# A change to a kernel

A Trainium2 kernel in raw Bass. Each change is traced through the code before it is run; then its result is given, and at the end why.

## The inputs

From the reference program:

~~~python
D_MODEL = 1024
BATCH = 1
SEQ = 256
DEPTH = 2
N_MEM = 256
SSM_WIDTH = D_MODEL // 2
SSM_GROUP = 16
SSM_GROUPS = SSM_WIDTH // SSM_GROUP
SSM_STATE = 64
DT_MIN = 1e-3
DT_MAX = 1e-1
POOL_WIDTH = D_MODEL // 2
POOL_WINDOWS = (2, 4, 8, 16)
POOL_GROUP = POOL_WIDTH // len(POOL_WINDOWS)
IN_COLS = SSM_WIDTH + POOL_WIDTH + 2 * D_MODEL
N_XHEADS = 4
XHEAD_DIM = D_MODEL // N_XHEADS
D_FF_DENSE = ((8 * D_MODEL // 3 + 127) // 128) * 128
N_EXPERTS = 8
TOP_K = 2
D_FF_EXPERT = 7 * D_MODEL // 2
N_DENSE = (DEPTH + 1) // 2
N_MOE = DEPTH // 2
ALPHA = (2 * DEPTH) ** 0.25
BETA = (8 * DEPTH) ** -0.25
LN_EPS = 1e-5
kernel_name = 'hybrid_s5_pool_xattn_moe_deepnorm'
~~~

The reference program's inputs, by name, type and shape:

~~~text
x: float32 [1, 256, 1024]
mem: float32 [1, 256, 1024]
ln_mix_g: float32 [2, 1024]
ln_mix_b: float32 [2, 1024]
w_in: float32 [2, 1024, 3072]
ssm_a_re: float32 [2, 32, 64]
ssm_a_im: float32 [2, 32, 64]
ssm_log_dt: float32 [2, 32]
ssm_b_re: float32 [2, 32, 64, 16]
ssm_b_im: float32 [2, 32, 64, 16]
ssm_c_re: float32 [2, 32, 16, 64]
ssm_c_im: float32 [2, 32, 16, 64]
ssm_d: float32 [2, 512]
ssm_w_glu: float32 [2, 512, 512]
ssm_b_glu: float32 [2, 512]
w_ssm_up: float32 [2, 512, 1024]
pool_w: float32 [2, 4, 128, 128]
pool_scale: float32 [2, 512]
w_pool_up: float32 [2, 512, 1024]
w_out: float32 [2, 1024, 1024]
ln_xa_g: float32 [2, 1024]
ln_xa_b: float32 [2, 1024]
xa_wq: float32 [2, 1024, 1024]
xa_wk: float32 [2, 1024, 1024]
xa_wv: float32 [2, 1024, 1024]
xa_wo: float32 [2, 1024, 1024]
ln_ffn_g: float32 [2, 1024]
ln_ffn_b: float32 [2, 1024]
ffn_w1: float32 [1, 1024, 2816]
ffn_w3: float32 [1, 1024, 2816]
ffn_w2: float32 [1, 2816, 1024]
moe_router: float32 [1, 1024, 8]
moe_w1: float32 [1, 8, 1024, 3584]
moe_w3: float32 [1, 8, 1024, 3584]
moe_w2: float32 [1, 8, 3584, 1024]
~~~

## The kernel

This version passes the check below. Parts that the changes do not touch are left out, as marked.

~~~python
from contextlib import ExitStack
import concourse.bass as bass
from concourse import mybir
F32 = mybir.dt.float32
F32R = mybir.dt.float32r
I32 = mybir.dt.int32
ALU = mybir.AluOpType
ACT = mybir.ActivationFunctionType
AX_X = mybir.AxisListType.X
P = 128
D = 1024
T = 256
DEPTH = 2
KD = D // P
TT = T // P
SSM_W = 512
KS = SSM_W // P
GROUP_W = 16
STATE_TILES = 16
# ... lines 20 to 37 left out
def plan():
    units, gemms, uses = [], {}, [0, 0]
    def pair_only(name):
        gemms[name] = {"first": len(units), "end": len(units)}
        take_pair(gemms[name])
# ... lines 43 to 46 left out
    def gemm(name, weight, stack, row0, rows, col0, cols, paired=True):
        per = UNIT // cols * P
        g = {"first": len(units), "cols": cols, "k": UNIT // cols}
        for r in range(row0, row0 + rows, per):
            units.append((weight, stack, r, UNIT // cols, col0, cols))
        g["end"] = len(units)
        if paired:
            take_pair(g)
        gemms[name] = g
    def halves(stage, layer, weight, rows, which=(0, 1)):
        for c in which:
            gemm((stage, layer, c), weight, layer, 0, rows, 512 * c, 512)
# ... lines 59 to 68 stand in the diff
        gemm(("glu", l, 0), "ssm_w_glu", l, 0, SSM_W, 0, 512)
        if l:
            halves("pool_up", l, "w_pool_up", SSM_W, (1,))
        halves("ssm_up", l, "w_ssm_up", SSM_W)
        halves("out", l, "w_out", D)
        halves("k", l, "xa_wk", D, (1,))
        halves("q", l, "xa_wq", D)
        first = len(units)
        for h in range(HEADS):
            for c in range(2):
                units.append(("xa_wo", l, D // HEADS * h, 2, 512 * c, 512))
        for c in range(2):
            gemms[("o", l, c)] = {"first": first, "end": len(units) - 1 + c}
            take_pair(gemms[("o", l, c)])
        if l == 0:
            halves("v", 1, "xa_wv", D, (0,))
            for c, cols in enumerate(FF_CHUNKS):
                gemm(("ffn1", c), "ffn_w1", 0, 0, D, 512 * c, cols)
                gemm(("ffn3", c), "ffn_w3", 0, 0, D, 512 * c, cols)
# ... lines 88 to 93 left out
            halves("k", 1, "xa_wk", D, (0,))
    return units, gemms
# ... lines 96 to 119 left out
        self.engine, self.sem, self.n, self.turns = engine, sem, 0, 0
    def add(self, instruction):
        instruction.then_inc(self.sem, 1)
        self.n += 1
# ... lines 124 to 128 left out
def build_trunk(nc, a, out):
    units, gemms = plan()
# ... lines 131 to 133 left out
    NJ = len(moe_units)
# ... lines 135 to 145 left out
    with ctx:
        def sb(name, shape, dt=F32, stack=ctx):
            return stack.enter_context(nc.sbuf_tensor(name, shape, dt))
        def sem(name):
            return ctx.enter_context(nc.semaphore(name))
# ... lines 151 to 153 left out
        x_tok = sb("x_tok", [P, TT, D])
        xs = sb("xs", [P, 16, T], F32R)
        v_sb = sb("v_sb", [P, 2, D])
        k_sb = sb("k_sb", [P, KD, T])
        ln_gb = sb("ln_gb", [P, 2, D])
        ident = sb("ident", [P, P])
        iota8 = sb("iota8", [P, 8])
        tiny = sb("tiny", [P, 64])
        small = sb("small", [P, 3, DEPTH, KS])
        pool_w = sb("pool_w", [P, KS, P])
        inv_count = sb("inv_count", [P, KS, PAD])
# ... lines 165 to 175 left out
        u_sb = sb("u_sb", [P, KS, T], F32, mixer)
        u_pool = sb("u_pool", [P, KS, PAD + T], F32, mixer)
# ... lines 178 to 180 left out
        b_t = sb("b_t", [P, 2, KS, P], F32, mixer)
        c_t = sb("c_t", [P, 2, STATE_TILES * 32], F32, mixer)
        first = ExitStack()
        wave = sb("wave", [P, 4096], F32, first)
        first.close()
# ... lines 186 to 199 left out
        acc = sb("acc", [P, TT, D], F32, moe)
        xts = sb("xts", [P, 2, TT, D], F32R, moe)
# ... lines 202 to 208 left out
        y_sb = sb("y_sb", [P, D], F32, moe)
# ... lines 210 to 220 left out
        ps = ctx.enter_context(nc.psum_tensor("ps", [P, 8, 512], F32))
        raw_landed = [sem(f"raw_landed{i}") for i in range(RAW)]
        hi_ready, lo_ready, unit_used = sem("hi_ready"), sem("lo_ready"), sem("unit_used")
        pair_free = [sem("pair_free0"), sem("pair_free1")]
        x_in, mem_in, par_in = [sem("x_in0"), sem("x_in1")], sem("mem_in"), sem("par_in")
        small_in, bc_in = sem("small_in"), [sem("bc_in0"), sem("bc_in1")]
        xtok_in, poolw_in, ln_in, moe_in = sem("xtok_in"), [sem("poolw_in0"), sem("poolw_in1")], sem("ln_in"), sem("moe_in")
        xs_hi, xs_ready = sem("xs_hi"), sem("xs_ready")
        ms_hi, ms_ready = sem("ms_hi"), sem("ms_ready")
        dve_order, dve_tail, pool_order = sem("dve_order"), sem("dve_tail"), sem("pool_order")
# ... lines 231 to 237 stand in the diff
        y_linear, y_gelu, ys_hi, ys_ready = sem("y_linear"), sem("y_gelu"), sem("ys_hi"), sem("ys_ready")
        pooled, pool_mixed, pool_scaled = sem("pooled"), sem("pool_mixed"), sem("pool_scaled")
        pad_ready = sem("pad_ready")
        mx_ready = sem("mx_ready")
        ln_var, ln_rstd, ln_shift, ln_norm = sem("ln_var"), sem("ln_rstd"), sem("ln_shift"), sem("ln_norm")
        ln_done, xt_done, xt_hi, xt_ready = sem("ln_done"), sem("xt_done"), sem("xt_hi"), sem("xt_ready")
        score_done, score_max, prob_exp, prob_ready = sem("score_done"), sem("score_max"), sem("prob_exp"), sem("prob_ready")
# ... lines 245 to 257 left out
        def evacuated(engine, name):
            g = gemms[name]
            engine.wait_ge(pair_free[g["pair"]], g["use"] + 1)
        def gemm_ended(engine, name):
            engine.wait_ge(unit_used, gemms[name]["end"])
        def pair_of(name):
            return ps[:, 2 * gemms[name]["pair"]:2 * gemms[name]["pair"] + 2, :]
        def blocks(ap):
            return ap.rearrange("p b (h t) -> p (b h) t", t=T)
        def freed(instruction, name):
            instruction.then_inc(pair_free[gemms[name]["pair"]], 1)
# ... lines 269 to 287 left out
        SSM_SLOTS = STATE_TILES + 8
# ... lines 289 to 291 left out
        def ssm_units(l):
            return gemms[("in", l, 4)]["first"] if l == 0 else gemms[("in", l, 2)]["first"] - 2
        def discretise(engine, order, l, done):
# ... lines 295 to 300 left out
            for k, (x, y, op) in enumerate(((b_re, b_im, ALU.subtract), (b_im, b_re, ALU.add))):
# ... lines 302 to 307 left out
        def phase_table(engine, order, l, j0, j1, scratch, done, between):
# ... lines 309 to 318 left out
            for m in TABLE_STEPS:
# ... lines 320 to 329 left out
                order.add(tt(cos[:, :, m:2 * m], t1, t2, ALU.subtract))
                order.add(tt(sin[:, :, m:2 * m], t3, t4, ALU.add))
                order.link(tt(pc_, sq[0], sq[1], ALU.subtract))
# ... lines 333 to 337 left out
        def window_means(engine, order, l, g):
# ... lines 339 to 348 left out
            engine.tensor_tensor(u[:, PAD:], s[:, PAD:], u[:, PAD:], ALU.subtract).then_inc(pooled, 1)
            engine.wait_ge(pooled, KS * l + g + 1)
# ... lines 351 to 393 left out
        def _(act):
            split = [0]
            def split_hi(n):
# ... lines 397 to 399 left out
                nc.scalar.activation(w_hi[:, n % SPLIT, :], raw[:, n % RAW, :], ACT.Copy).then_inc(hi_ready, 1)
            def splits_to(n):
                while split[0] < min(n + LEAD, N0 + LEAD):
                    split_hi(split[0])
                    split[0] += 1
            for h in range(2):
                act.wait_ge(x_in[h], 16)
                nc.scalar.activation(xs[:, 4 * h:4 * h + 4, :], wave[:, 1024 * h:1024 * h + 1024].rearrange("p (k t) -> p k t", t=T),
                                     ACT.Copy).then_inc(xs_hi, 1)
                splits_to(1 - LEAD + h)
            splits_to(1)
            act.dma_start(wave[:, 2048:4096].rearrange("p (k t) -> p k t", t=T), a["mem_t"]).then_inc(mem_in, 16)
            act.dma_start(x_tok[:, :, :], a["x"].rearrange("(t p) d -> p t d", p=P)).then_inc(xtok_in, 16)
            splits_to(3)
            act.wait_ge(mem_in, 16)
            nc.scalar.activation(ms[:, 0:8, :], wave[:, 2048:4096].rearrange("p (k t) -> p k t", t=T),
# ... lines 416 to 421 stand in the diff
                freed(fn(pair_of(name)), name)
            def values(l, c):
                epilogue(("v", l, c), lambda p: nc.scalar.activation(v_sb[:, :, 512 * c:512 * c + 512], p, ACT.Copy))
            def keys(l, c):
                epilogue(("k", l, c), lambda p: nc.scalar.activation(k_sb[:, 4 * c:4 * c + 4, :], blocks(p), ACT.Copy))
            def hi_of_x(i, tiles=range(TT)):
                for t in tiles:
                    act.wait_ge(xt_done, TT * i + t + 1)
                    src = ps[:, 4 + 2 * t:6 + 2 * t, :].rearrange("p b (k t) -> p (b k) t", t=P)
                    nc.scalar.activation(xs[:, 0:8, t * P:(t + 1) * P], src, ACT.Copy).then_inc(xt_hi, 1)
            def normalise(i, tensor):
                for t in range(TT):
                    act.wait_ge(ln_shift, TT * i + t + 1)
                    nc.scalar.activation(tensor[:, t, :], tensor[:, t, :], ACT.Identity,
                                         scale=tiny[:, 4 * t + 2:4 * t + 3], bias=tiny[:, 4 * t + 3:4 * t + 4]
                                         ).then_inc(ln_norm, 1)
            for l in range(DEPTH):
                base = ssm_units(l)
                def copy_y(h):
                    splits_to(base + STATE_TILES // 2 * (h + 1) + Y_LAG)
                    act.wait_ge(y_used, STATE_TILES * l + STATE_TILES // 2 * (h + 1))
                    if h or l:
                        act.wait_ge(y_turned, 2 * l + h)
                    nc.scalar.activation(y_tok, ps[:, 6 + h, :].rearrange("p (t c) -> p t c", t=TT), ACT.Copy).then_inc(y_copied, 1)
                epilogue(("in", l, 0), lambda p: nc.scalar.activation(u_sb[:, :, :], blocks(p), ACT.Copy))
                def copy_b():
                    act.wait_ge(bt_done, l + 1)
                    nc.scalar.activation(b_t[:, :, :, :], ps[:, 4:6, :].rearrange("p r (j s) -> p r j s", s=P),
                                         ACT.Copy).then_inc(bt_ready, 1)
                if l:
                    copy_b()
                if l == 0:
                    act.wait_ge(pad_ready, 1)
                epilogue(("in", l, 1), lambda p: nc.scalar.activation(u_pool[:, :, PAD:PAD + T], blocks(p), ACT.Copy))
                for c in range(2, 6):
                    epilogue(("in", l, c), lambda p, c=c: nc.scalar.activation(
                        gates[:, 4 * (c - 2):4 * (c - 2) + 4, :], blocks(p), ACT.Sigmoid))
                    if l == 0 and c == 2:
# ... lines 460 to 479 stand in the diff
                    act.wait_ge(y_gelu, 2 * l + h + 1)
                    nc.scalar.activation(xs[:, 2 * h:2 * h + 2, :], y_v[:, 2 * h:2 * h + 2, :], ACT.Copy).then_inc(ys_hi, 1)
# ... lines 482 to 492 stand in the diff
                splits_to(gemms[("k", l, 1)]["end"] - 1)
                hi_of_x(3 * l, (0,))
                keys(l, 1)
                hi_of_x(3 * l, (1,))
                for c in range(2):
                    epilogue(("q", l, c), lambda p, c=c: nc.scalar.activation(
                        q_v[:, 4 * c:4 * c + 4, :], blocks(p), ACT.Copy, scale=1.0 / 16.0))
                def exponent(h):
                    act.wait_ge(score_max, HEADS * l + h + 1)
                    for t in range(TT):
                        last = nc.scalar.activation(probs[:, h % 2, t, :], ps[:, 4 + h % 2, T * t:T * t + T], ACT.Exp,
# ... lines 504 to 509 stand in the diff
                    n = HEADS * l + h
                    act.wait_ge(pt_done, n + 1)
                    nc.scalar.activation(probs_t[:, h % 2, :, :], ps[:, 6, :].rearrange("p (m t) -> p m t", t=T),
                                         ACT.Copy).then_inc(pt_ready, 1)
                    act.wait_ge(pv_done, n + 1)
                    nc.scalar.activation(xs[:, 2 * h:2 * h + 2, :], ps[:, 7, :].rearrange("p (b t) -> p b t", t=T),
                                         ACT.Copy).then_inc(at_hi, 1)
                    if h + 2 < HEADS:
                        exponent(h + 2)
                    splits_to(gemms[("o", l, 0)]["first"] + 2 * h + 1)
                splits_to(gemms[("o", l, 1)]["end"])
                normalise(3 * l + 1, x_tok)
                if l == 0:
                    splits_to(gemms[("v", 1, 0)]["end"] - 1)
                hi_of_x(3 * l + 1, (0,))
                if l == 0:
                    values(1, 0)
                hi_of_x(3 * l + 1, (1,))
                if l == 0:
                    for c, cols in enumerate(FF_CHUNKS):
                        name, f = ("ffn1", c), cols // P
                        splits_to(gemms[name]["end"])
# ... lines 532 to 534 left out
                        freed(nc.scalar.activation(sil_v[:, c % 2, 0:f, :], blocks(pair_of(name))[:, 0:f, :], ACT.Silu), name)
                    splits_to(gemms[("ffn2", len(FF_CHUNKS) - 1, 1)]["end"])
                    normalise(2, x_tok)
                    splits_to(gemms[("k", 1, 0)]["end"] - 1)
                    hi_of_x(2, (0,))
                    act.wait_ge(bb_ready, 2)
                    keys(1, 0)
                    hi_of_x(2, (1,))
            act.wait_ge(ln_done, 2 * 5)
            nc.scalar.activation(xts[:, 0, :, :], x_tok[:, :, :], ACT.Copy).then_inc(xts_hi, 1)
# ... lines 545 to 550 stand in the diff
                act.wait_ge(misc_filled, r + 1 + turn_)
                nc.scalar.activation(xe[:, buffer, i // 2, 4 * (i % 2):4 * (i % 2) + 4, :],
                                     ps[:, 6 + r % 2, :].rearrange("p (k s) -> p k s", s=P),
                                     ACT.Copy).then_inc(misc_free[r % 2], 1)
            for i in range(4):
                tokens_out(i, i, 0, 0)
            def job(j, h):
                filled = NR * j + (NR * h + FIRST)
                def through(n0, n1):
                    for i in range(n0 + LEAD, n1 + LEAD):
# ... lines 561 to 563 left out
                        nc.scalar.activation(w_hi[:, m % SPLIT, :], raw[:, m % RAW, :], ACT.Copy).then_inc(hi_ready, 1)
                for i, (kind, c) in enumerate(stages):
                    for n in range(4 * i, 4 * i + 4):
# ... lines 567 to 570 left out
                        for r in rounds_at.get(n + 1, ()):
                            what, q = rounds[r][:2]
                            bank = ps[:, 6 + r % 2, :]
                            if what == "turn":
                                act.wait_ge(misc_filled, filled + (r + 1))
                                nc.scalar.activation(het[:, q % 2, 0, :, :], bank.rearrange("p (k s) -> p k s", s=P),
                                                     ACT.Copy).then_inc(het_hi, 1)
                            elif what == "gates":
                                act.wait_ge(misc_filled, filled + (r + 1))
                                nc.scalar.activation(gsel_t[:, :, :], bank[:, 0:TT * P].rearrange("p (t s) -> p t s", s=P),
                                                     ACT.Copy).then_inc(misc_free[r % 2], 1)
# ... lines 582 to 584 left out
                nc.scalar.activation(y_sb[:, :], ps[:, 4:6, :].rearrange("p b c -> p (b c)"), ACT.Copy).then_inc(y_ready, 1)
# ... lines 586 to 595 left out
        def _(dve):
# ... lines 597 to 601 left out
            stt = nc.vector.scalar_tensor_tensor
            def split_lo(n, shift):
                dve.wait_ge(hi_ready, n + 1 + shift)
                tt(w_lo[:, n % SPLIT, :], raw[:, n % RAW, :], w_hi[:, n % SPLIT, :].bitcast(F32),
                   ALU.subtract).then_inc(lo_ready, 1)
            def splits_to(n):
                while split[0] < min(n + LEAD, N0 + LEAD):
                    split_lo(split[0], 0)
                    split[0] += 1
            def hi_lo(hi, lo, src, last_sem):
                link(nc.vector.tensor_copy(hi, src))
                tt(lo, src, hi.bitcast(F32), ALU.subtract).then_inc(last_sem, 1)
            def lo_of_input(src, dst, h, hi_sem, h_sem, done):
                dve.wait_ge(hi_sem, h_sem)
                tt(dst[:, 8 + h[0]:8 + h[1], :], src.rearrange("p (k t) -> p k t", t=T), dst[:, h[0]:h[1], :].bitcast(F32),
                   ALU.subtract).then_inc(done, 1)
            early = {8: lambda: lo_of_input(wave[:, 0:1024], xs, (0, 4), xs_hi, 1, xs_ready),
                     11: lambda: lo_of_input(wave[:, 1024:2048], xs, (4, 8), xs_hi, 2, xs_ready)}
            for n, at in enumerate((9, 12, 16, 22, 29, 36, 43, 50, 57, 64, 71, 78)):
                early[at] = lambda n=n: splits_to(n + 1 - LEAD)
# ... lines 622 to 631 left out
            def exp_exact(dst, x):
                link(ts(A, x, -170.0, 100.0, ALU.max, ALU.min))
                link(ts(B, A, 1.4426950408889634, MAGIC, ALU.mult, ALU.add))
                link(ts(B, B, MAGIC, None, ALU.subtract))
                link(stt(C, B, -0.693359375, A, ALU.mult, ALU.add))
                link(stt(C, B, 2.12194440e-4, C, ALU.mult, ALU.add))
                link(ts(E, C, 1.9875691500e-4, None, ALU.mult))
                for k in (1.3981999507e-3, 8.3334519073e-3, 4.1665795894e-2, 1.6666665459e-1, 5.0000001201e-1, 1.0):
                    link(stt(E, E, k, C, ALU.add, ALU.mult))
                link(ts(E, E, 1.0, None, ALU.add))
                link(ts(A, B, 0.5, MAGIC, ALU.mult, ALU.add))
                link(ts(A, A, MAGIC, None, ALU.subtract))
                link(tt(B, B, A, ALU.subtract))
# ... lines 645 to 653 left out
            link(ts(A, A, MAGIC, None, ALU.subtract))
            link(stt(TH, A, -6.28125, TH, ALU.mult, ALU.add))
            link(stt(TH, A, -1.9350051879882812e-3, TH, ALU.mult, ALU.add))
            link(stt(TH, A, -3.0199159819591886e-7, TH, ALU.mult, ALU.add))
# ... lines 658 to 661 left out
            link(stt(C, C, -1.6666654611e-1, B, ALU.add, ALU.mult))
            link(stt(SIN, C, 1.0, A, ALU.add, ALU.mult))
            link(ts(C, B, 2.443315711809948e-5, -1.388731625493765e-3, ALU.mult, ALU.add))
            link(tt(C, C, B, ALU.mult))
            link(stt(C, C, 4.166664568298827e-2, B, ALU.add, ALU.mult))
            link(stt(C, C, -0.5, B, ALU.add, ALU.mult))
            link(ts(COS, C, 1.0, None, ALU.add))
            for _ in range(2):
                link(tt(A, SIN, SIN, ALU.mult))
                link(stt(SIN, SIN, 2.0, COS, ALU.mult, ALU.mult))
# ... lines 672 to 674 left out
            link(ts(A, A, 1.0, None, ALU.subtract))
# ... lines 676 to 685 left out
            link(tt(E, E, F, ALU.subtract))
# ... lines 687 to 689 left out
            splits_to(9)
            dve.wait_ge(bc_in[0], 48)
            discretise(nc.vector, order, 0, bb_ready)
            splits_to(10)
# ... lines 694 to 696 left out
            tt(router_s[:, 1, :], router[:, :], router_s[:, 0, :].bitcast(F32), ALU.subtract).then_inc(router_ready, 1)
            splits_to(11)
            dve.wait_ge(bt_done, 1)
            after = {1: 11, 2: 12, 4: 12, 8: 13, 16: 14, 32: 15, 64: 16}
            phase_table(nc.vector, order, 0, 0, TABLE_DVE, [prod[:, 512 * i:512 * i + 512] for i in range(4)], table0_ready,
                        lambda m: splits_to(after[m]))
            def rotate(l, j):
# ... lines 704 to 710 left out
                if n >= 2:
                    dve.wait_ge(spun, n - 1)
# ... lines 713 to 720 left out
            def scan(l, q, half):
                w = wave_v[:, q % 2]
                dve.wait_ge(spun, STATE_TILES * l + 4 * q + 4)
                if True:
# ... lines 725 to 734 left out
                    if not half:
# ... lines 736 to 741 left out
                        link(tt(carry[:, 2, :], carry[:, 0, :], carry[:, 1, :], ALU.subtract))
                        link(tt(carry[:, 0, :], zi, c, ALU.mult))
                        link(tt(carry[:, 3, :], carry[:, 3, :], carry[:, 0, :], ALU.add))
            def layer_norm(i, sources, tensor, released=None, scaled=True):
                st = tiny[:, 32:56].rearrange("p (t h s) -> p t h s", t=TT, h=2)
                for half in range(2):
                    if scaled:
                        wait, bank, release = sources[half]
                        wait()
                        for t in range(TT):
                            xt = tensor[:, t, 512 * half:512 * half + 512]
                            last = stt(xt, xt, ALPHA, bank(t), ALU.mult, ALU.add)
# ... lines 754 to 757 left out
                    for t in range(TT):
# ... lines 759 to 762 left out
                        if half:
                            settle()
                            link(nc.vector.bn_aggr(tiny[:, 4 * t:4 * t + 2], st[:, t, :, :].rearrange("p h s -> p (h s)")))
                            ts(tiny[:, 8 + t:9 + t], tiny[:, 4 * t + 1:4 * t + 2], LN_EPS, None, ALU.add).then_inc(ln_var, 1)
                for t in range(TT):
                    dve.wait_ge(ln_rstd, TT * i + t + 1)
                    stt(tiny[:, 4 * t + 3:4 * t + 4], tiny[:, 4 * t:4 * t + 1], -1.0, tiny[:, 4 * t + 2:4 * t + 3],
# ... lines 770 to 777 left out
            def rest_and_filler(i, rest, filler):
                first_, end = gemms[filler]["first"], gemms[filler]["end"]
                rest(0)
                splits_to(first_ + 1)
                rest(1)
                splits_to(end - 1)
                lo_of_x(i, (0,))
                splits_to(end)
                lo_of_x(i, (1,))
            def paired_source(name, half_tokens):
                g = gemms[name]
                return (lambda: (splits_to(g["end"]), gemm_ended(dve, name)), lambda t: ps[:, 2 * g["pair"] + t, :], lambda ins: freed(ins, name))
            def lo_of_x(i, tiles=range(TT)):
                for t in tiles:
                    dve.wait_ge(xt_hi, TT * i + t + 1)
                    src = ps[:, 4 + 2 * t:6 + 2 * t, :].rearrange("p b (k t) -> p (b k) t", t=P)
                    tt(xs[:, 8:16, t * P:(t + 1) * P], src, xs[:, 0:8, t * P:(t + 1) * P].bitcast(F32),
                       ALU.subtract).then_inc(xt_ready, 1)
            for l in range(DEPTH):
                base = ssm_units(l)
                splits_to(base)
                if l == 0:
                    dve.wait_ge(table0_ready, 1)
                else:
                    dve.wait_ge(table_ready, 2)
                dve.wait_ge(bc_in[l], 48)
                ts(c_t[:, 1, :], c_t[:, 1, :], -1.0, None, ALU.mult).then_inc(c_ready, 1)
                def linear(h):
                    dve.wait_ge(y_turned, 2 * l + h + 1)
                    if h == 0:
                        evacuated(dve, ("in", l, 0))
                    for f in (2 * h, 2 * h + 1):
                        last = stt(y_v[:, f, :], u_sb[:, f, :], small[:, 0, l, f:f + 1], ps[:, 6 + h, T * (f % 2):T * (f % 2) + T],
# ... lines 811 to 814 left out
                def combine(j):
                    n = STATE_TILES * l + j
                    p = prod_v[:, j % 2]
                    dve.wait_ge(prod_ready, n + 1)
                    if n >= 2:
                        dve.wait_ge(y_used, n - 1)
                    add(tt(h_buf[j % 2][:, 0, :], p[:, 0, 0, :], p[:, 1, 1, :], ALU.subtract))
                    tt(h_buf[j % 2][:, 1, :], p[:, 0, 1, :], p[:, 1, 0, :], ALU.add).then_inc(h_ready, 1)
                def lo_of_y(h):
# ... lines 824 to 829 stand in the diff
                        dve.wait_ge(table_ready, 1)
                    if i % 4 < 2 and i >= 4:
                        scan(l, i // 4 - 1, i % 4)
# ... lines 833 to 847 stand in the diff
                        scan(l, STATE_TILES // 4 - 1, i % 4)
                    if i < STATE_TILES + H_LAG:
# ... lines 850 to 857 stand in the diff
                def gate_pool(c):
                    name = ("pool_up", l, c)
                    splits_to(gemms[name]["end"])
                    gemm_ended(dve, name)
                    g = gates[:, 8 + 4 * c:12 + 4 * c, :]
# ... lines 863 to 870 stand in the diff
                gate_pool(1)
                for c in range(2):
                    name = ("ssm_up", l, c)
                    splits_to(gemms[name]["end"])
                    gemm_ended(dve, name)
                    g = gates[:, 4 * c:4 * c + 4, :]
                    freed(tt(g, blocks(pair_of(name)), g, ALU.mult), name)
                    evacuated(dve, name)
                    evacuated(dve, ("pool_up", l, c))
# ... lines 880 to 883 left out
                rest = layer_norm(3 * l, [paired_source(("out", l, c), c) for c in range(2)], x_tok,
                                  [lambda c=c: evacuated(dve, ("out", l, c)) for c in range(2)])
                rest_and_filler(3 * l, rest, ("k", l, 1))
                splits_to(gemms[("q", l, 1)]["end"])
                def maximum(h):
                    n, o = HEADS * l + h, 4 * (h % 2)
                    dve.wait_ge(score_done, n + 1)
                    link(nc.vector.tensor_reduce(tiny[:, 56:58], ps[:, 4 + h % 2, :].rearrange("p (t m) -> p t m", t=TT), AX_X, ALU.max))
                    ts(tiny[:, 16 + o:18 + o], tiny[:, 56:58], -1.0, None, ALU.mult).then_inc(score_max, 1)
                    dve.wait_ge(score_max, n + 1)
                def divide(h):
                    n, o = HEADS * l + h, 4 * (h % 2)
                    dve.wait_ge(prob_exp, n + 1)
                    link(nc.vector.reciprocal(tiny[:, 58:60], tiny[:, 24 + o:26 + o]))
                    for t in range(TT):
                        last = ts(probs[:, h % 2, t, :], probs[:, h % 2, t, :], tiny[:, 58 + t:59 + t], None, ALU.mult)
# ... lines 900 to 906 left out
                for h in range(HEADS):
# ... lines 908 to 910 left out
                    tt(xs[:, 8 + 2 * h:10 + 2 * h, :], ps[:, 7, :].rearrange("p (b t) -> p b t", t=T),
                       xs[:, 2 * h:2 * h + 2, :].bitcast(F32), ALU.subtract).then_inc(at_ready, 1)
                    if h + 2 < HEADS:
                        maximum(h + 2)
                    splits_to(gemms[("o", l, 0)]["first"] + 2 * h + 1)
                rest = layer_norm(3 * l + 1, [paired_source(("o", l, c), c) for c in range(2)], x_tok,
                                  [lambda c=c: evacuated(dve, ("o", l, c)) for c in range(2)])
# ... lines 918 to 923 left out
                if l == 0:
                    for c, cols in enumerate(FF_CHUNKS):
                        name, f = ("ffn3", c), cols // P
                        splits_to(gemms[name]["end"])
                        gemm_ended(dve, name)
                        evacuated(dve, ("ffn1", c))
# ... lines 930 to 932 left out
                        freed(tt(h_, blocks(pair_of(name))[:, 0:f, :], h_, ALU.mult), name)
                        evacuated(dve, name)
                        hi_lo(hs[:, c % 2, 0, 0:f, :], hs[:, c % 2, 1, 0:f, :], h_, hs_ready)
                    last = ("ffn2", len(FF_CHUNKS) - 1, 1)
                    rest = layer_norm(2, [(lambda h=h: (splits_to(gemms[last]["end"] - 1 + h), gemm_ended(dve, ("ffn2", len(FF_CHUNKS) - 1, h))),
# ... lines 938 to 947 left out
            tt(xts[:, 1, :, :], x_tok[:, :, :], xts[:, 0, :, :].bitcast(F32), ALU.subtract).then_inc(xts_ready, 1)
# ... lines 949 to 961 left out
            link(stt(lg2, oh1, -1e30, lg, ALU.mult, ALU.add))
            best(lg2, m2, i2, oh2)
            tt(diff, m2, m1, ALU.subtract).then_inc(expo_in, 1)
# ... lines 965 to 972 left out
            link(tt(pos, incl, over_, ALU.subtract))
            link(ts(base_o, iota8[:, :], -128.0, 128.0 * (EXPERTS - 1), ALU.mult, ALU.add))
            link(stt(base_o, pos, 128.0, base_o, ALU.mult, ALU.add))
# ... lines 976 to 978 left out
            link(stt(dexp, per_expert(iota8[:, :]), 128.0, dexp, ALU.mult, ALU.add))
# ... lines 980 to 983 left out
            def select(t):
                link(ts(gsel2[:, t, :], iota[:, :], dest[:, 0, t:t + 1], None, ALU.is_equal))
                stt(sel[:, t, :], iota[:, :], dest[:, 1, t:t + 1], gsel2[:, t, :], ALU.is_equal, ALU.add).then_inc(sel_ready, 1)
# ... lines 987 to 994 left out
            for o in range(OVER_MAX):
                link(stt(sel_o, pos, float(o), over_, ALU.is_equal, ALU.mult))
# ... lines 997 to 1007 left out
            def job(j, steps):
                order.turns = steps * j
                for i, (kind, c) in enumerate(stages):
                    for n in range(4 * i, 4 * i + 4):
# ... lines 1012 to 1016 left out
                        for r in rounds_at.get(n + 1, ()):
# ... lines 1018 to 1020 left out
                            elif what == "turn":
                                dve.wait_ge(het_hi, q + 1 + FE_CHUNKS * j)
                                tt(het[:, q % 2, 1, :, :], ps[:, 6 + r % 2, :].rearrange("p (k s) -> p k s", s=P),
                                   het[:, q % 2, 0, :, :].bitcast(F32), ALU.subtract).then_inc(misc_free[r % 2], 1)
# ... lines 1025 to 1055 left out
        def _(pool):
            order = Order(pool, pool_order)
            def load_ln(i):
# ... lines 1059 to 1062 left out
                pool.dma_start(ln_gb[:, 0, :], a[g][l:l + 1, :].broadcast_to([P, D])).then_inc(ln_in, 16)
                pool.dma_start(ln_gb[:, 1, :], a[b][l:l + 1, :].broadcast_to([P, D])).then_inc(ln_in, 16)
            def deviation(i):
                for t in range(TT):
                    pool.wait_ge(ln_var, TT * i + t + 1)
                    nc.gpsimd.tensor_tensor(tiny[:, 4 * t + 2:4 * t + 3], tiny[:, 8 + t:9 + t], tiny[:, 60:61],
# ... lines 1069 to 1073 left out
            pool.dma_start(small[:, :, :, :], a["chan_par"]).then_inc(small_in, 16)
            pool.dma_start(ident[:, :], a["c_ident"]).then_inc(small_in, 16)
# ... lines 1076 to 1080 left out
            order.link(nc.gpsimd.memset(tiny[:, 60:61], -0.5))
            pool.wait_ge(prep_ready, 1)
            phase_table(nc.gpsimd, order, 0, TABLE_DVE, STATE_TILES, [v_sb[:, i // 2, 512 * (i % 2):512 * (i % 2) + 512] for i in range(4)], table_ready,
                        lambda m: None)
            for l in range(DEPTH):
# ... lines 1086 to 1089 left out
                for i in range(STATE_TILES + 5):
# ... lines 1091 to 1105 left out
                    if i < STATE_TILES:
# ... lines 1107 to 1110 left out
                        nc.gpsimd.tensor_tensor(w[:, 1, :], w[:, 1, :], r2[:, T:2 * T], ALU.subtract).then_inc(spun, 1)
                    if WINDOWS_AT <= i < WINDOWS_AT + KS:
                        if i == WINDOWS_AT:
                            evacuated(pool, ("in", l, 1))
                        window_means(nc.gpsimd, order, l, i - WINDOWS_AT)
                pool.wait_ge(y_turned, 2 * (l + 1))
                pool.wait_ge(pooled, KS * (l + 1))
# ... lines 1118 to 1122 left out
                if l == 0:
# ... lines 1124 to 1130 left out
                    phase_table(nc.gpsimd, order, 1, 0, STATE_TILES, [x[:, 1024 * i:1024 * i + 1024] for x, i in ((prod, 0), (prod, 1), (wave, 2), (wave, 3))], table_ready,
# ... lines 1132 to 1140 left out
        def _(pe):
# ... lines 1142 to 1145 left out
            def claim(name):
                g = gemms[name]
                if g["use"]:
                    pe.wait_ge(pair_free[g["pair"]], g["use"])
            def by_feature(name, hi, lo, hook=None):
                g = gemms[name]
                claim(name)
                out_ = blocks(pair_of(name))
                fs, k = g["cols"] // P, 0
                for n in range(g["first"], g["end"]):
                    wh, wl = take(n, g["cols"])
                    for i in range(g["k"]):
                        for f in range(fs):
                            w = wh[:, i, f * P:(f + 1) * P]
                            mm(out_[:, f, :], w, hi(k + i), start=(k + i == 0 and f % 2 == 0), stop=False, skip_group_check=True)
                            mm(out_[:, f, :], w, lo(k + i), start=False, stop=False, skip_group_check=True)
                    pe.wait_ge(lo_ready, n + 1)
                    for i in range(g["k"]):
                        for f in range(fs):
                            last = mm(out_[:, f, :], wl[:, i, f * P:(f + 1) * P], hi(k + i), start=False,
                                      stop=(n == g["end"] - 1 and i == g["k"] - 1), skip_group_check=True)
                    last.then_inc(unit_used, 1)
                    k += g["k"]
                    if hook:
                        hook(n)
# ... lines 1171 to 1183 left out
            def by_token(name, hi, lo, banks=None, first_=True, last_=True, hook=None):
                g = gemms[name]
                if banks is None:
                    claim(name)
                    banks = [2 * g["pair"] + t for t in range(TT)]
                for n in range(g["first"], g["end"]):
                    k = (n - g["first"]) * g["k"]
                    token_unit(n, g["cols"], banks, hi, lo, k, first_ and k == 0, last_ and n == g["end"] - 1)
                    if hook:
                        hook(n)
# ... lines 1194 to 1196 left out
            x_hl, mem_hl, mx_hl = pair(xs, 8), pair(ms, 8), pair(mx, 8)
            y_hl = pair(xs, 4)
            p_hl = (lambda k: xs[:, 8 + k, :], lambda k: xs[:, 12 + k, :])
            def turn_b(l):
                pe.wait_ge(bb_ready, l + 1)
                for r in range(2):
                    for q in range(KS):
                        last = nc.tensor.transpose(ps[:, 4 + r, q * P:(q + 1) * P], bb[:, r, q * P:(q + 1) * P], ident[:, :])
                last.then_inc(bt_done, 1)
            def ssm_step(l, i):
                if i == 0:
                    pe.wait_ge(bt_ready, l + 1)
                    evacuated(pe, ("in", l, 0))
# ... lines 1210 to 1231 left out
            def turn_first(i, filler):
                return lambda n: turn_x(i, (0,)) if n == gemms[filler]["end"] - 2 else None
            def turn_y(l, h):
                pe.wait_ge(y_copied, 2 * l + h + 1)
                for f in range(2):
                    for t in range(TT):
                        last = nc.tensor.transpose(ps[:, 6 + h, T * f + P * t:T * f + P * t + P], y_tok[:, t, f * P:(f + 1) * P], ident[:, :])
                last.then_inc(y_turned, 1)
            def turn_x(i, tiles=range(TT)):
                for t in tiles:
                    pe.wait_ge(ln_done, TT * i + t + 1)
                    for k in range(KD):
                        last = nc.tensor.transpose(ps[:, 4 + 2 * t + k // 4, P * (k % 4):P * (k % 4) + P],
                                                   x_tok[:, t, k * P:(k + 1) * P], ident[:, :])
# ... lines 1246 to 1250 left out
            for l in range(DEPTH):
                if l:
                    pe.wait_ge(xt_ready, TT * 3)
                by_feature(("in", l, 0), *x_hl, hook=None if l else second_half_of_x)
                if l == 0:
                    pe.wait_ge(small_in, 80)
                if l:
                    turn_b(l)
                base = ssm_units(l)
                step = lambda n: ssm_step(l, n - base) if n >= base else None
                for c in range(1, 6):
                    by_feature(("in", l, c), *x_hl, hook=step)
# ... lines 1263 to 1272 stand in the diff
                for g in range(KS):
# ... lines 1274 to 1279 stand in the diff
                    by_feature(("pool_up", l, 1), *p_hl, hook=step)
                assert gemms[("pool_up", l, 1 if l == 0 else 0)]["end"] - base == SSM_SLOTS
                turn_y(l, 1)
                def second_half_of(name, sem_, value):
                    middle = (gemms[name]["first"] + gemms[name]["end"]) // 2 - 1
                    return lambda n: pe.wait_ge(sem_, value) if n == middle else None
                pe.wait_ge(ys_ready, 4 * l + 1)
                by_feature(("glu", l, 0), *y_hl, hook=second_half_of(("glu", l, 0), ys_ready, 4 * l + 2))
                if l:
                    by_feature(("pool_up", l, 1), *p_hl)
                pe.wait_ge(ys_ready, 4 * l + 3)
                by_feature(("ssm_up", l, 0), *y_hl, hook=second_half_of(("ssm_up", l, 0), ys_ready, 4 * l + 4))
                by_feature(("ssm_up", l, 1), *y_hl)
                pe.wait_ge(mx_ready, 2 * l + 1)
                by_token(("out", l, 0), *mx_hl, hook=second_half_of(("out", l, 0), mx_ready, 2 * l + 2))
                by_token(("out", l, 1), *mx_hl)
                by_feature(("k", l, 1), *mem_hl, hook=turn_first(3 * l, ("k", l, 1)))
                turn_x(3 * l, (1,))
                pe.wait_ge(xt_ready, TT * (3 * l + 1))
                by_feature(("q", l, 0), *x_hl)
                by_feature(("q", l, 1), *x_hl)
                for c in range(2):
                    evacuated(pe, ("q", l, c))
                    evacuated(pe, ("k", l, c))
# ... lines 1304 to 1312 left out
                def turn_probs(h):
# ... lines 1314 to 1317 left out
                    for t in range(TT):
                        for m in range(2):
                            last = nc.tensor.transpose(ps[:, 6, T * m + P * t:T * m + P * t + P],
                                                       probs[:, h % 2, t, m * P:(m + 1) * P], ident[:, :])
# ... lines 1322 to 1332 left out
                def out_of(h, c):
                    n, g = gemms[("o", l, 0)]["first"] + 2 * h + c, gemms[("o", l, c)]
# ... lines 1335 to 1351 left out
                if l == 0:
                    by_token(("v", 1, 0), *mem_hl, hook=turn_first(1, ("v", 1, 0)))
                turn_x(3 * l + 1, (1,) if l == 0 else range(TT))
                pe.wait_ge(xt_ready, TT * (3 * l + 2))
                if l == 0:
                    def down(c):
# ... lines 1358 to 1360 left out
                        for h in range(2):
                            by_token(("ffn2", c, h), hi, lo, banks=[4 + h, 6 + h], first_=(c == 0), last_=(c == len(FF_CHUNKS) - 1))
                    for c in range(len(FF_CHUNKS)):
                        by_feature(("ffn1", c), *x_hl)
                        by_feature(("ffn3", c), *x_hl)
# ... lines 1366 to 1368 left out
                    by_feature(("k", 1, 0), *mem_hl, hook=turn_first(2, ("k", 1, 0)))
# ... lines 1370 to 1372 left out
            for k in range(KD):
                for s, (x_part, r_part) in enumerate(((0, 0), (8, 0), (0, 1))):
                    last = mm(ps[0:EXPERTS, 4, 0:T], rhs[r_part][:, k, :], xs[:, x_part + k, :],
# ... lines 1376 to 1378 left out
            for t in range(TT):
                last = nc.tensor.transpose(ps[:, 5, t * EXPERTS:(t + 1) * EXPERTS], logits_t[:, t * P:(t + 1) * P],
                                           ident[0:EXPERTS, 0:EXPERTS])
# ... lines 1382 to 1406 left out
            def job(j, h):
                base = NJ * j + NJ * h
                chunks = FE_CHUNKS * j + FE_CHUNKS * h
                def misc(n):
                    for r in rounds_at.get(n, ()):
# ... lines 1412 to 1421 left out
                        elif what == "gates":
                            pe.wait_ge(gsel_ready, TT * j + (TT * h + TT))
                            for t in range(TT):
                                last = nc.tensor.transpose(ps[:, 6 + r % 2, t * P:(t + 1) * P], gsel[:, t, :], ident[:, :])
                            last.then_inc(misc_filled, 1)
                        else:
                            pe.wait_ge(w3_free, chunks + (1 + q + 1))
                            for k in range(4):
                                last = nc.tensor.transpose(ps[:, 6 + r % 2, k * P:(k + 1) * P], he[:, q % 2, k * P:(k + 1) * P], ident[:, :])
                            last.then_inc(misc_filled, 1)
                def products(n, bank, x_hi, x_lo, k0, first_, last_):
                    wh, wl = take(N0 + n, 512, base)
# ... lines 1434 to 1436 left out
                    pe.wait_ge(lo_ready, base + (N0 + n + 1))
# ... lines 1438 to 1468 left out
def build(nc, arrays):
    a = {k: nc.dram_tensor(f"in_{k}", list(v.shape), F32, kind="ExternalInput").ap() for k, v in arrays.items()}
    out = nc.dram_tensor("out_0", [T, D], F32, kind="ExternalOutput").ap()
    build_trunk(nc, a, out)
_AS_THEY_ARE = ["ln_mix_g", "ln_mix_b", "w_in", "ssm_w_glu", "w_ssm_up", "w_pool_up", "w_out", "ln_xa_g", "ln_xa_b",
                "xa_wq", "xa_wk", "xa_wv", "xa_wo", "ln_ffn_g", "ln_ffn_b", "ffn_w1", "ffn_w3", "ffn_w2"]
def lay_out(inputs):
# ... lines 1476 to 1497 left out
    a["chan_par"] = np.stack([i[n].reshape(L, KS, P).transpose(2, 0, 1) for n in ("ssm_d", "ssm_b_glu", "pool_scale")], axis=1)
# ... lines 1499 to 1506 left out
    a["c_inv"] = np.broadcast_to(np.stack([1.0 / np.minimum(steps, f(2 ** (g + 1))) for g in range(KS)]), (P, KS, PAD))
    return {k: np.ascontiguousarray(v) for k, v in a.items()}
def kernel(**inputs):
# ... lines 1510 to 1515 left out
    return r.results[0]["out_0"].reshape(1, T, D)
~~~

## The check

Each version is built for the chip and then run in the instruction-level simulator with its race detector on. The run must end, and the outputs must be finite and agree with the reference within bounds. A version can fail by a data race, a semaphore race, a deadlock, NaN or inf, wrong values, a read of memory that it has not written, or a refusal by the build. The simulator fills memory that was never written with NaN and refuses most reads of bytes that still belong to an earlier tile. The race detector takes semaphore waits and drains, with what follows from them, as order. Queue order serves between TensorE's matmuls and transposes, except in the row-tile case below; on another engine it does not order a compute instruction's write after an earlier compute instruction's read, whatever the distance. It also counts as data races, when nothing orders them, two engines on one PSUM bank and 32-partition quadrant, reads included; two matmuls from different row tiles of one tiling mode into one bank and quadrant; and two Pool instructions in which different Q7 cores both read or both write the same 16 partitions, the cores being counted from each operand's start partition. A wait on an engine's compute instruction covers its earlier compute instructions. Most reads of SBUF or PSUM bytes last written under another tensor's name are refused, padding included.

## Change 1, to the kernel above

~~~diff
--- before.py
+++ after.py
@@ -59,10 +59,12 @@
     for l in range(DEPTH):
         for c in range(6):
             gemm(("in", l, c), "w_in", l, 0, D, 512 * c, 512)
-        halves("v", l, "xa_wv", D, (0, 1) if l == 0 else (1,))
+        if l == 0:
+            halves("v", l, "xa_wv", D, (0,))
+        pair_only(("pool_mix", l))
+        halves("v", l, "xa_wv", D, (1,))
         if l == 0:
             halves("k", l, "xa_wk", D, (0,))
-        pair_only(("pool_mix", l))
         halves("pool_up", l, "w_pool_up", SSM_W, (0,))
         if l == 0:
             halves("pool_up", l, "w_pool_up", SSM_W, (1,))
@@ -231,7 +233,7 @@
         bb_ready, bt_done, bt_ready = sem("bb_ready"), sem("bt_done"), sem("bt_ready")
         table_ready, table0_ready = sem("table_ready"), sem("table0_ready")
         y_copied, y_turned = sem("y_copied"), sem("y_turned")
-        spun = sem("spun")
+        spun, half_gate, warmed = sem("spun"), sem("half_gate"), sem("warmed")
         prep_ready = sem("prep_ready")
         bu_done, rotated, z_ready = sem("bu_done"), sem("rotated"), sem("z_ready")
         prod_ready, h_ready, y_used = sem("prod_ready"), sem("h_ready"), sem("y_used")
@@ -416,6 +418,8 @@
                                  ACT.Copy).then_inc(ms_hi, 1)
             act.wait_ge(small_in, 80)
             nc.scalar.activation(router_s[:, 0, :], router[:, :], ACT.Copy).then_inc(router_hi, 1)
+            def warm(function):
+                nc.scalar.activation(tiny[:, 61:62], ident[:, 0:1], function).then_inc(warmed, 1)
             def epilogue(name, fn):
                 splits_to(gemms[name]["end"])
                 gemm_ended(act, name)
@@ -460,20 +464,19 @@
                         copy_b()
                     if l == 1 and c == 5:
                         copy_y(0)
-                for c in ((0, 1) if l == 0 else (1,)):
-                    if l == 0 and c == 0:
-                        act.wait_ge(table_ready, 1)
-                    values(l, c)
-                    if l == 0 and c == 1:
-                        copy_y(0)
-                if l == 0:
-                    keys(0, 0)
+                if l == 0:
+                    act.wait_ge(table_ready, 1)
+                    values(0, 0)
                 act.wait_ge(pool_mixed, l + 1)
                 gemm_ended(act, ("in", l, 5))
                 for g in range(KS):
-                    last = nc.scalar.activation(xs[:, 8 + g, :], blocks(pair_of(("pool_mix", l)))[:, g, :],
-                                                ACT.Copy, scale=small[:, 2, l, g:g + 1])
-                last.then_inc(pool_scaled, 1)
+                    nc.scalar.activation(xs[:, 8 + g, :], blocks(pair_of(("pool_mix", l)))[:, g, :],
+                                         ACT.Copy, scale=small[:, 2, l, g:g + 1]).then_inc(pool_scaled, 1)
+                values(l, 1)
+                if l == 0:
+                    copy_y(0)
+                    keys(0, 0)
+                warm(ACT.Gelu_apprx_tanh)
                 def gelu_y(h):
                     act.wait_ge(y_linear, 2 * l + h + 1)
                     nc.scalar.activation(y_v[:, 2 * h:2 * h + 2, :], y_v[:, 2 * h:2 * h + 2, :], ACT.Gelu_apprx_tanh).then_inc(y_gelu, 1)
@@ -482,11 +485,14 @@
                 gelu_y(0)
                 copy_y(1)
                 gelu_y(1)
+                warm(ACT.Sigmoid)
                 splits_to(gemms[("glu", l, 0)]["end"])
                 gemm_ended(act, ("glu", l, 0))
                 for f in range(KS):
                     last = nc.scalar.activation(u_sb[:, f, :], blocks(pair_of(("glu", l, 0)))[:, f, :], ACT.Sigmoid,
                                                 bias=small[:, 1, l, f:f + 1])
+                    if f == 1:
+                        last.then_inc(half_gate, 1)
                 freed(last, ("glu", l, 0))
                 splits_to(gemms[("out", l, 1)]["end"])
                 normalise(3 * l, x_tok)
@@ -504,6 +510,7 @@
                                                     bias=tiny[:, 16 + 4 * (h % 2) + t:17 + 4 * (h % 2) + t],
                                                     accum_out=tiny[:, 24 + 4 * (h % 2) + t:25 + 4 * (h % 2) + t])
                     last.then_inc(prob_exp, 1)
+                warm(ACT.Exp)
                 exponent(0)
                 exponent(1)
                 for h in range(HEADS):
@@ -545,6 +552,7 @@
             nc.scalar.activation(acc[:, :, :], x_tok[:, :, :], ACT.Copy, scale=ALPHA).then_inc(w1_free, 1)
             act.wait_ge(scored, 1)
             nc.scalar.activation(logits_t, ps[0:EXPERTS, 4, 0:T], ACT.Copy).then_inc(scored_out, 1)
+            warm(ACT.Exp)
             act.wait_ge(expo_in, 1)
             nc.scalar.activation(rs[:, 3, :], rs[:, 2, :], ACT.Exp).then_inc(expo_done, 1)
             def tokens_out(i, r, buffer, turn_):
@@ -824,6 +832,15 @@
                     dve.wait_ge(ys_hi, 2 * l + h + 1)
                     tt(xs[:, 4 + 2 * h:6 + 2 * h, :], y_v[:, 2 * h:2 * h + 2, :], xs[:, 2 * h:2 * h + 2, :].bitcast(F32),
                        ALU.subtract).then_inc(ys_ready, 1)
+                def pooling_lo():
+                    for g in range(KS):
+                        dve.wait_ge(pool_scaled, KS * l + g + 1)
+                        last = stt(xs[:, 12 + g, :], blocks(pair_of(("pool_mix", l)))[:, g, :], small[:, 2, l, g:g + 1],
+                                   xs[:, 8 + g, :].bitcast(F32), ALU.mult, ALU.subtract)
+                        if g < KS - 1:
+                            add(last)
+                    freed(last, ("pool_mix", l))
+                mixed = gemms[("pool_mix", l)]["first"] - base - 1
                 for i in range(STATE_TILES):
                     splits_to(base + 1 + i)
                     if l == 0 and i == TABLE_DVE:
@@ -833,15 +850,8 @@
                     rotate(l, i)
                     if i >= H_LAG:
                         combine(i - H_LAG)
-                def pooling_lo():
-                    dve.wait_ge(pool_scaled, l + 1)
-                    for g in range(KS):
-                        last = stt(xs[:, 12 + g, :], blocks(pair_of(("pool_mix", l)))[:, g, :], small[:, 2, l, g:g + 1],
-                                   xs[:, 8 + g, :].bitcast(F32), ALU.mult, ALU.subtract)
-                        if g < KS - 1:
-                            add(last)
-                    freed(last, ("pool_mix", l))
-                mixed = gemms[("pool_mix", l)]["first"] - base - 1
+                    if i == mixed:
+                        pooling_lo()
                 for i in range(STATE_TILES, SSM_SLOTS):
                     splits_to(base + 1 + i)
                     if i < STATE_TILES + 2:
@@ -850,8 +860,9 @@
                         combine(i - H_LAG)
                     if i == mixed:
                         pooling_lo()
+                    if i == SSM_SLOTS - 4:
                         linear(0)
-                    if i == mixed + 1:
+                    if i == SSM_SLOTS - 3:
                         lo_of_y(0)
                 linear(1)
                 lo_of_y(1)
@@ -863,8 +874,11 @@
                     freed(tt(g, blocks(pair_of(name)), g, ALU.mult), name)
                 gate_pool(0)
                 splits_to(gemms[("glu", l, 0)]["end"])
-                evacuated(dve, ("glu", l, 0))
                 for h in range(2):
+                    if h == 0:
+                        dve.wait_ge(half_gate, l + 1)
+                    else:
+                        evacuated(dve, ("glu", l, 0))
                     hf = slice(2 * h, 2 * h + 2)
                     link(tt(y_v[:, hf, :], y_v[:, hf, :], u_sb[:, hf, :], ALU.mult))
                     hi_lo(xs[:, hf, :], xs[:, 4 + 2 * h:6 + 2 * h, :], y_v[:, hf, :], ys_ready)
@@ -1263,10 +1277,8 @@
                     if l == 0 and c == 2:
                         turn_b(l)
                 pe.wait_ge(ms_ready, 1)
-                for c in ((0, 1) if l == 0 else (1,)):
-                    by_token(("v", l, c), *mem_hl, hook=step)
-                if l == 0:
-                    by_feature(("k", l, 0), *mem_hl, hook=step)
+                if l == 0:
+                    by_token(("v", l, 0), *mem_hl, hook=step)
                 pe.wait_ge(pooled, KS * (l + 1))
                 pe.wait_ge(poolw_in[l], 16)
                 claim(("pool_mix", l))
@@ -1274,6 +1286,9 @@
                     last = mm(blocks(pair_of(("pool_mix", l)))[:, g, :], pool_w[:, g, :], u_pool[:, g, PAD:PAD + T],
                               start=True, stop=True)
                 last.then_inc(pool_mixed, 1)
+                by_token(("v", l, 1), *mem_hl, hook=step)
+                if l == 0:
+                    by_feature(("k", l, 0), *mem_hl, hook=step)
                 evacuated(pe, ("pool_mix", l))
                 by_feature(("pool_up", l, 0), *p_hl, hook=step)
                 if l == 0:
~~~

### Trace

1. The diff, hunk by hunk.
 - plan(): order for l=0 becomes in0..5, v0, pool_mix pair, v1, k0, pool_up; for l=1 in0..5, pool_mix, v1, pool_up0.
 - Semaphores half_gate and warmed are added.
 - ACT gains warm(): reads ident[:,0:1], writes tiny[:,61:62], increments warmed.
 - ACT: values(0,0), then pool scaling with one pool_scaled increment per group, then values(l,1), copy_y(0) and keys(0,0) for l=0, then warm(Gelu).
 - ACT: warm(Sigmoid), half_gate at f==1, and warm(Exp) twice.
 - DVE: pooling_lo moves up, waits per group, and may be called in either slot loop; linear(0) and lo_of_y(0) get fixed slots.
 - DVE: the glu product waits half_gate for h=0.
 - PE: v(l,1) and k(0,0) follow pool_mix.

2. Unit counts. UNIT is hidden; `gemm` uses per = UNIT // cols * P, and the `xa_wo` units carry two 128-row blocks of 512 columns, so UNIT = 1024. A 1024x512 gemm is 4 units and a 512x512 gemm is 2. SSM_SLOTS = 24. For l=0 base = first of in4 = 16. in4, in5 take slots 0..7, v0 8..11, v1 12..15, k0 16..19, pool_up0 20..21, pool_up1 22..23. The assertion `gemms[("pool_up", l, 1 ...)]["end"] - base == SSM_SLOTS` gives 24. For l=1 base = first of in2 minus 2: in1's second half 0..1, in2..in5 2..17, v1 18..21, pool_up0 22..23: 24. The assertion holds.

3. `mixed = gemms[("pool_mix", l)]["first"] - base - 1`. l=0: 12-1 = 11, inside the first loop; l=1: 18-1 = 17, inside the second. Each loop has a call, so pooling_lo runs once per layer.

4. Pair rotation. take_pair is hidden, but use counts in call order and two pairs (uses has two entries) alternate or are similarly derived. PE claim order must equal plan order: PE does v0, claim pool_mix, v1, k0, evacuated pool_mix, pool_up0. Plan order is the same. For l=1: pool_mix, v1, pool_up0, the same. The old pool_mix came after k0.

5. Does freeing follow that order? l=0, with alternating pairs: in0 p0, in1 p1, ..., in5 p1, v0 p0, mix p1, v1 p0, k0 p1, pool_up0 p0, pool_up1 p1. k0's claim needs mix freed, which DVE does after pooling_lo at i=11. v1's claim needs v0 freed, by ACT. pool_up0 needs v1 freed by ACT. The frees follow the use order on each pair, because ACT frees v1 before pool_up0 starts and DVE frees mix before k0 starts.

6. Deadlock question at l=0: can pooling_lo at DVE slot 11 be reached and completed? PE needs pooled >= 4 before mixing, from Pool's window_means at i = WINDOWS_AT..WINDOWS_AT+3 (constant hidden). Pool's loop at step i uses waits partly hidden; its `spun` for i follows rotate(l,i) on DVE, `rotated`. DVE at i=11 has issued rotate 0..11 before pooling_lo, and has done scan(l,1,·) at i=8,9, which need spun >= 8. Pool can reach the spin of step 11 with those rotations. Windows finish if WINDOWS_AT+3 <= 11. In the old code window means were only needed by slot 19 for l=0. If WINDOWS_AT were 9 or more, Pool step 12 would need rotate 12, which DVE issues after pooling_lo: a cycle. The deciding constant is left out.

7. Test PE side: ssm_step hooks run with each unit. The step for slot 11 follows v0's last unit; then pool_mix. ssm_step(l,11) needs hidden earlier DVE products (h_ready of lagging tiles) already issued by DVE for i<=11. Order in DVE slot 11: splits_to(base+12) supplies lo of units through base+11+LEAD, so PE's v0 units are fed. rotate(11) waits bu_done, produced by ssm_step 11 or an earlier slot; PE issues it before pool_mix. combine precedes pooling_lo in the slot. No PE instruction between slot 11 and pool_mix waits on DVE slot 12, as far as printed.

8. ACT in the same window. l=0: `act.wait_ge(table_ready, 1)` then values(0,0), because Pool's table scratch lies in v_sb. DVE slot TABLE_DVE waits table_ready too, so that adds nothing. values(0,0) calls splits_to(end of v0 = base+12). Then `pool_mixed >= 1`, `gemm_ended(in5)`, scaling. PE v1 needs hi splits through its units; `splits_to` runs LEAD ahead, and ACT's next splits come in values(0,1), after scaling. pool_mixed needs only earlier units. Closed.

9. copy_y(0) timing. It waits y_used >= 8 and does splits_to(base+8+Y_LAG). It was placed after values(0,1) when v1 ended at slot 15; v1 still ends at slot 15 (12..15), so its position in units is unchanged. For l=1 it sits at c==5, unchanged. linear(0) formerly ran at i==mixed: old mixed for l=0 was 20-1=19, l=1 22-1=21. New: SSM_SLOTS-4 = 20 and lo_of_y(0) 21 for both layers. linear(0) waits y_turned, which PE issues in a hidden ssm_step line; old l=0 was one slot earlier, old l=1 one later. For l=1 at DVE slot 20, y_turned must come from PE without DVE slot 21: l=0 already met it at 19, and the hidden ssm_step is indexed by i alone in both layers, so 20 is later than a working 19. copy_y(0) for l=1 occurs during c==5, before that.

10. lo_of_y(0) at l=1, slot 21, waits ys_hi from ACT's gelu_y(0). ACT reaches it after values(1,1), which splits to v1's end = base+22 and waits unit_used of that end. gelu_y(0) therefore needs PE's v1 last unit, slot 21, whose lo split DVE issues by splits_to(base+22) at slot 21 start, before lo_of_y. PE also runs step hooks for slots 18..20 before unit 21; slot 20's combine is issued. PE unit 21's matmuls precede its hook, so unit_used arrives. l=0: ACT after keys(0,0), end base+20, satisfied by slot 21. Old l=0 lo_of_y was slot 20 with k0's end also base+20. Closed.

11. xs hazards. Scaling writes xs[:,8:12] and pooling_lo xs[:,12:16]; these are read by in gemms as x lo. ACT waits gemm_ended in5, printed; DVE follows pool_scaled. p_hl reads by pool_up wait `evacuated(pe, pool_mix)`, which DVE gives after the last stt; earlier stts are covered by its last. ys use xs[0:8] only, and gelu_y(0) comes after the in5 wait. In old l=0 v/k gemms read ms, not xs. Closed.

12. Bank contact. Scaling g=0 raises pool_scaled, letting DVE read bank of mix pair while ACT still reads it: groups g=0,1 share one bank (256 columns each, T=256), as `blocks` maps two h per bank. After pool_scaled reaches KS*l+1, DVE's stt g=0 reads bank 2p while ACT's activation g=1 reads the same bank 2p over all 128 partitions. Nothing makes DVE await g=1: `dve.wait_ge(pool_scaled, KS * l + g + 1)` with g=0 asks only the first. Before, the single increment came after all four. The Trainium skill's PSUM page says ScalarE read with VectorE read on one bank and quadrant collides; the check counts it as a data race.

13. The remaining additions. warm writes tiny column 61 repeatedly from ACT; printed tiny uses are 0..31, 32..56, 56..59 and 60, so 61 is free. But write after write on ACT has no wait of its own; each is separated by ACT's own wait on y_gelu or by cross-engine waits that carry earlier ACT instructions.

14. Weighing. The WINDOWS_AT question cannot be settled on the printed lines. The same-bank read in step 12 is unordered on every schedule in both layers, and is met at layer 0. A data race is the forecast.

Verdict before the run: it fails with a data race (chance of passing: 6 in 100).

### Result

The version failed with a data race.

~~~text
PsumBankConflict: PSUM bank conflict (core 0): DVE READ(ps) and the earlier Activation READ(ps) both use PSUM bank 2, partitions 0-31, and nothing orders them: the earlier instruction is Activation instruction #47 and engine DVE is only synchronized with Activation instructions through #46.
Prior Instruction I-2845 : ACT Activation out=[dt.float32r@xs_set+2304:[[4096, 128], [1, 256]]] in=[dt.float32@ps_set+1280:[[4096, 128], [1, 256]], 0, dt.float32@small_set+17:[[24, 128], [1, 1]], 0] func=ActivationFunctionType.Copy  update:S[pool_scaled]++1
Current Instruction I-6044 : DVE TensorScalarPtr wait:S[pool_scaled]>=1 out=[dt.float32r@xs_set+3072:[[4096, 128], [1, 256]]] in=[dt.float32@ps_set+1024:[[4096, 128], [1, 256]], dt.float32@small_set+16:[[24, 128], [1, 1]], dt.float32@xs_set+2048:[[4096, 128], [1, 256]]] op0=AluOpType.mult reverse0=False op1=AluOpType.subtract reverse1=False apply_transpose=False is_tensor_scalar_addr=False is_scalar_tensor_tensor=True is_tensor_tensor_scan=False negate_second_output=False  update:S[dve_order]++1
~~~

## Trying a fix

Step 12 found it: DVE's g = 0 read at ps+1024 shares bank 2 with Activation #47, the g = 1 read at ps+1280, while `pool_scaled` >= 1 covers only #46. DVE must await both groups of a bank; rounding each wait up keeps the early per-bank start.

~~~diff
--- before.py
+++ after.py
@@ -835,5 +835,5 @@
                 def pooling_lo():
                     for g in range(KS):
-                        dve.wait_ge(pool_scaled, KS * l + g + 1)
+                        dve.wait_ge(pool_scaled, KS * l + 2 * (g // 2) + 2)
                         last = stt(xs[:, 12 + g, :], blocks(pair_of(("pool_mix", l)))[:, g, :], small[:, 2, l, g:g + 1],
                                    xs[:, 8 + g, :].bitcast(F32), ALU.mult, ALU.subtract)
~~~

The waits become 2, 2, 4, 4 above `KS * l`, so ACT has finished with a bank before DVE reads it; groups 2 and 3 lie in the next bank. ACT issues all four scalings without waiting on DVE between them, so no cycle is added. The message shows DVE getting past the wait at layer 0, which eases the `WINDOWS_AT` doubt. The moved `linear(0)`, the `warm` calls and left-out lines could still hide a second fault. Chance of passing: 80 in 100.

The patched version deadlocked.

~~~text
DeadlockException: Deadlock detected!
simulate(): machine quiescent with 43 timeline(s) still parked — deadlock:
  core 0 I-10262: parked on DeviceAcquire { device: Engine { engine: PE, component: WAIT_STAGE }, role: OTHER, parts: DeviceParts { mask: 65535, mode: 0 } }
  core 0 I-10262: parked on SemWait { wait: SyncWait { sync_type: semaphore, id: 146, ant_name: Some("h_ready"), wait_mode: sem_ge_imm, wait_value: Some(15), wait_reg: None }, receive_overhead_ns: 29 }
  core 0 I-10263: parked on DeviceAcquire { device: Engine { engine: PE, component: WAIT_STAGE }, role: OTHER, parts: DeviceParts { mask: 65535, mode: 0 } }
  core 0 I-10264: parked on DeviceAcquire { device: Engine { engine: PE, component: WAIT_STAGE }, role: OTHER, parts: DeviceParts { mask: 65535, mode: 0 } }
[cut]
~~~

### A second try, on top of the first

The message is cut, but no bank conflict shows any longer: the first fault is likely gone, with a cycle behind it. PE I-10262 waits for `h_ready` >= 15, DVE's `combine(14)`. At layer 0 `keys(0, 0)` takes ACT's hi splits to base + 20, through unit base + 19 + LEAD. `gelu_y(0)` then waits for `y_linear`, and only `copy_y(1)` after it splits further. DVE's slot 20 opens with `splits_to(base + 21)`, which waits for hi unit base + 20 + LEAD, before its combine and `linear(0)`. ACT and DVE wait on each other; `combine(14)` likely belongs to slot 20. `i == SSM_SLOTS - 4` set it off; the old layer 0 slot was 19. Layer 1 has `values(1, 1)` splitting to base + 22, so 20 suits it. A repair must give `linear(0)` by slot 19 at layer 0.

~~~diff
--- before.py
+++ after.py
@@ -861,5 +861,5 @@
                     if i == mixed:
                         pooling_lo()
-                    if i == SSM_SLOTS - 4:
+                    if i == SSM_SLOTS - 5 + l:
                         linear(0)
                     if i == SSM_SLOTS - 3:
~~~

Layer 0 runs `linear(0)` in slot 19, which needs hi only to base + 20, as in the passing kernel. ACT then leaves `gelu_y(0)`, and `copy_y(1)` splits on for slots 20 and 21. `lo_of_y(0)` at 21 comes later than either wait needs. Layer 1 keeps slot 20, one before its old place; it rests on the left-out `turn_y` call being tied to the step number. An unseen race in layer 1 is the other risk. Chance of passing: 82 in 100.

The patched version passed the check.

The run confirms in the simulator both the per-bank wait and the earlier `linear(0)`; it was not run on a chip. This cures race and cycle, giving up slot 20 at layer 0. "A repair must give `linear(0)` by slot 19" is too strong: ACT splitting to base + 21 before `gelu_y(0)` would also break this cycle, as far as the printed lines show. The second try left out the unprinted `Y_LAG`, and guessed at `combine(14)`'s slot and the `turn_y` call.

## Why change 1 failed

The rule is in the Trainium skill's PSUM page and the check's text: two engines may not access one bank and quadrant at the same time, reads included. Before the change only the last scaling activation incremented `pool_scaled`, and DVE waited for it once, so all four ACT reads were covered.

On a chip, the page measured ScalarE read against VectorE read raising `PSUM_COLLISION` and returning wrong data, so a chip is exposed whenever the two overlap.

The second fault was a cycle between two streams that run the weight splits ahead. ACT and DVE each make their half of a split inside their own program order. ACT must therefore have issued every high half that DVE's low halves wait for before ACT waits on something that DVE gives only after those low halves. Before the change layer 0 gave `y_linear` one slot earlier, and ACT's splits reached that far.

The trace in hindsight. The forecast was right, by the real cause, in step 12. In step 8, the reason in "DVE slot TABLE_DVE waits table_ready too, so that adds nothing" is not settled by the printed lines, because `TABLE_DVE` is not printed. The conclusion holds all the same: Pool runs that `phase_table` before its loop of `spun` increments, and DVE's `scan` already waits for `spun` at slot 4.

Step 10 is wrong to call l=0 closed: it checked the low split of slot 21 and the end of `keys(0, 0)`, but not the high split that DVE's slot 20 awaits. The failing run reported only the race; the first try's deadlock brought this out, and it also means that the unprinted `Y_LAG` does not let `copy_y(0)` split far enough. Step 9 shows the slot move but tests only `y_turned` against it.

Steps 6, 7 and 9 rested on left-out lines (`WINDOWS_AT`, `ssm_step`), step 4 on `take_pair`. The pass of the patched version settles for the simulator step 6's doubt about a cycle, since `pooling_lo` stays at slot `mixed` there, and step 9's at layer 1, where `linear(0)` stays at slot 20. It likewise passes with `warm` and `half_gate` in place.

To carry over. When one completion count between two engines that access PSUM is split into finer ones, check that each count covers every access of the first engine to the same bank and quadrant that nothing else orders against the second engine's access, not just the columns that the second one touches. When a producer moves to a later slot, check also that its waiter on the other engine has first issued all that the new slot waits for.
